# A change to a kernel

A Trainium2 kernel in Tile. Each change is traced through the code before it is run; then its result is given, and at the end why.

## The inputs

From the reference program:

~~~python
D_MODEL = 1024
BATCH = 1
SEQ = 1024
DEPTH = 1
DEC_BATCH = 8
DEC_SEQ = 16
PAST_LEN = 256
CHUNK = 64
EPS = 1e-6
MLA_HEADS = 16
QK_NOPE = 64
QK_ROPE = 32
V_HEAD = 64
Q_LORA = 384
KV_LORA = 256
ROPE_THETA = 10000.0
MLA_SCALE = (QK_NOPE + QK_ROPE) ** -0.5
Q_BLOCK = 128
GM_CHUNK = 128
GM_GROUPS = 8
GM_WIDTH = 1024
GM_GROUP_DIM = GM_WIDTH // GM_GROUPS
N_MEM = 256
MEM_HEADS = 4
MEM_HEAD_DIM = 128
MEM_SCALE = MEM_HEAD_DIM ** -0.5
PEER_HEADS = 8
N_KEYS = 128
N_EXPERTS = N_KEYS * N_KEYS
PEER_TOPK = 16
PEER_QDIM = 256
PEER_HALF = PEER_QDIM // 2
PEER_BLOCK = 128
IN_TOTAL = Q_LORA + KV_LORA + QK_ROPE + 2 * GM_WIDTH + 2 * D_MODEL
kernel_name = 'hybrid_mla_gmlp_peer_stream_step'
~~~

The reference program's inputs, by name, type and shape:

~~~text
x_prompt: float32 [1, 1024, 1024]
x_sample: float32 [8, 16, 1024]
cache_mla_ckv: float32 [1, 8, 256, 256]
cache_mla_krope: float32 [1, 8, 256, 32]
cache_mem_k: float32 [1, 8, 256, 4, 128]
cache_mem_v: float32 [1, 8, 256, 4, 128]
mem_prompt: float32 [1, 256, 1024]
g_mix: float32 [1, 1024]
w_in: float32 [1, 1024, 4768]
g_q_lat: float32 [1, 384]
w_uq: float32 [1, 384, 1536]
g_qn: float32 [1, 64]
g_qr: float32 [1, 32]
g_kv_lat: float32 [1, 256]
g_kr: float32 [1, 32]
w_uk: float32 [1, 256, 1024]
w_uv: float32 [1, 256, 1024]
g_kn: float32 [1, 64]
w_oa: float32 [1, 1024, 1024]
g_gm: float32 [1, 1024]
w_s: float32 [1, 8, 128, 128]
b_s: float32 [1, 8, 128]
w_ob: float32 [1, 1024, 1024]
w_o: float32 [1, 1024, 1024]
g_xattn: float32 [1, 1024]
g_mem: float32 [1, 1024]
w_cq: float32 [1, 1024, 512]
g_cq: float32 [1, 128]
w_ck: float32 [1, 1024, 512]
g_ck: float32 [1, 128]
w_cv: float32 [1, 1024, 512]
w_co: float32 [1, 512, 1024]
g_ffn: float32 [1, 1024]
w_pq: float32 [1, 1024, 2048]
sub_keys: float32 [1, 8, 2, 128, 128]
peer_u: float32 [1, 16384, 1024]
peer_v: float32 [1, 16384, 1024]
~~~

## The kernel

This version passes the check below. Parts that the changes do not touch are left out, as marked.

~~~python
from contextlib import ExitStack
import numpy as np
import concourse.bass as bass
import concourse.bacc as bacc
import concourse.tile as tile
from concourse import mybir
from concourse.bass_utils import run_bass_kernel_spmd
F32 = mybir.dt.float32
F32R = mybir.dt.float32r
BF = mybir.dt.bfloat16
I32 = mybir.dt.int32
U32 = mybir.dt.uint32
AF = mybir.ActivationFunctionType
ALU = mybir.AluOpType
AX = mybir.AxisListType
PSUM = bass.MemoryType.PSUM
DRAM = bass.MemoryType.DRAM
P = 128
D = 1024
SEQ = 1024
NST, STOK, PAST = 8, 16, 256
NTILE = 9
SAMPLE = 8
H = 16
QLAT, KVLAT, ROPE, NOPE, QKD, VH = 384, 256, 32, 64, 96, 64
MH, MD, NMEM = 4, 128, 256
EPS = 1e-6
MLA_SCALE = float(96 ** -0.5)
MEM_SCALE = float(128 ** -0.5)
NEG = -1e30
PAIRS = [(a, 16 // (a + 1)) for a in range(16)]
NCAND = sum(n for _, n in PAIRS)
DENSE = (3, 4, 5, 6)
SUPER = 4
GROUPS = [(0,), (1, 2), (3, 4, 5), (6, 7, 8)]
TMAX = 3 * P
DIAG = 24 + 8 * 32
LAG = 5
A4 = 10
PLAG = (0, 2, 3)
GATHER = 1456.0
ROUTE = 4000.0
DEFER = 6000.0
RPACE = True
NORM = True
POV = 'tr'
TAIL = 7000.0
SCATTER = 4000.0
HURRY = 1.0
BANDWIDTH = 360.0
ET = mybir.EngineType
MANUAL = ()
PACE = True
NOSYNC = mybir.DependencyInfo(mybir.DependencyClass.NoSync, mybir.DependencyReason.DATA)
def pack(w, ncol):
    k, n = w.shape
    return np.ascontiguousarray(w.reshape(k // P, P, n // ncol, ncol).transpose(2, 1, 0, 3))
def cols(v):
    return v.reshape(-1, P).T
def rope_tables():
    inv = (np.float32(10000.0) ** (-np.arange(16, dtype=np.float32) / np.float32(16))).astype(np.float32)
    pos = np.concatenate([np.arange(SEQ), np.tile(PAST + np.arange(STOK), NST)]).astype(np.float32)
    ang = (pos[:, None] * inv[None, :]).astype(np.float32).reshape(NTILE, P, 16).transpose(1, 0, 2)
    c, s = np.cos(ang).astype(np.float32), np.sin(ang).astype(np.float32)
    return np.concatenate([c, c], -1), np.concatenate([-s, s], -1)
def layout(i):
    f = {k: np.asarray(v)[0] if k not in ('x_prompt', 'x_sample', 'mem_prompt') else np.asarray(v)
         for k, v in i.items()}
    a = {}
    a['x'] = np.concatenate([f['x_prompt'].reshape(SEQ, D), f['x_sample'].reshape(P, D)], 0)
    a['mem'] = f['mem_prompt'].reshape(NMEM, D)
    past = f['cache_mla_ckv']
    a['past'] = np.concatenate([past.transpose(0, 2, 1).reshape(NST, 2, P, PAST).transpose(0, 2, 1, 3),
                                past.reshape(NST, 2, P, KVLAT).transpose(0, 2, 1, 3)], 2)
    a['kropeT'] = f['cache_mla_krope'].transpose(0, 2, 1)
    a['cmk'] = f['cache_mem_k'].transpose(2, 3, 0, 1)
    a['cmv'] = f['cache_mem_v'].reshape(NST, 2, P, MH, MD).transpose(3, 2, 0, 1, 4).reshape(MH, P, 16, MD)
    w = f['w_in']
    o = np.cumsum([0, QLAT, KVLAT + ROPE, D, D, D, D])
    a['w_cq_lat'] = w[:, o[0]:o[1]].reshape(2, 4, P, QLAT).transpose(0, 2, 1, 3)
    a['w_ckv'] = w[:, o[1]:o[2]].reshape(2, 4, P, KVLAT + ROPE).transpose(0, 2, 1, 3)
    a['w_zu'] = pack(w[:, o[2]:o[3]], 256)
    a['w_zv'] = pack(w[:, o[3]:o[4]], 256)
    a['w_ga'] = pack(w[:, o[4]:o[5]], 256)
    a['w_gb'] = pack(w[:, o[5]:o[6]], 256)
    uq = f['w_uq'].reshape(QLAT, H, QKD)
    a['w_uq'] = pack(np.concatenate([uq[:, :, :NOPE].reshape(QLAT, -1), uq[:, :, NOPE:].reshape(QLAT, -1)], 1), 512)
    a['w_uk'] = pack(f['w_uk'], 1024)
    a['w_ukT'] = f['w_uk'].reshape(KVLAT, 2, 8 * NOPE).transpose(1, 2, 0).reshape(2, 8, NOPE, KVLAT).transpose(0, 2, 1, 3)
    a['w_uv'] = pack(f['w_uv'], 1024)
    for n in ('w_oa', 'w_ob', 'w_o', 'w_pq', 'w_cq', 'w_ck', 'w_cv'):
        a[n] = pack(f[n], 256)
    a['w_co'] = pack(f['w_co'], 512)
    a['skT'] = f['sub_keys'].transpose(3, 0, 1, 2).reshape(P, 16, P)
    a['wsT'] = f['w_s'].transpose(2, 0, 1)
    a['bs'] = f['b_s'].reshape(1, 8, P)
    a['bs_s'] = np.tile(f['b_s'][:, None, :STOK], (1, NST, 1)).reshape(1, 8, P)
    a['gcol'] = np.concatenate([cols(f[n]) for n in ('g_mix', 'g_xattn', 'g_ffn', 'g_gm', 'g_mem', 'g_q_lat', 'g_cq')], 1)
    a['gqk'] = np.stack([f['g_qn'], f['g_kn']], 1)
    gq, gk = f['g_qr'], f['g_kr']
    sw = lambda v: np.concatenate([v[16:], v[:16]])
    a['grow'] = np.concatenate([gq, sw(gq), gk, sw(gk), f['g_kv_lat'], f['g_ck'], f['g_ffn'], f['g_gm']])[None]
    rc, rs = rope_tables()
    a['rope'] = np.stack([rc, rs], 1)
    ident = np.eye(P, dtype=np.float32)
    blk = np.where(np.arange(P)[:, None] // STOK == np.arange(P)[None] // STOK, 0.0, NEG).astype(np.float32)
    tril = (np.arange(P)[:, None] <= np.arange(P)[None]).astype(np.float32)
    iota = np.tile(np.arange(P, dtype=np.float32)[None], (P, 1))
    a['const'] = np.concatenate([ident, blk, tril, iota], 1)
    a['peer_u'], a['peer_v'] = f['peer_u'], f['peer_v']
    a['uT'] = f['peer_u'].reshape(P, P, 8, P).transpose(0, 3, 2, 1)
    return {k: np.ascontiguousarray(v) for k, v in a.items()}
OUTS = {'y': (SEQ + P, D), 'ckv': (SEQ + P, KVLAT), 'kr': (SEQ + P, ROPE), 'mk': (NMEM, MH * MD),
        'mv': (NMEM, MH * MD), 'vg': (P, D)}
def bc(ap, shape):
    return ap.to_broadcast(shape)
class Net:
    def __init__(self, ctx, tc, A, groups=GROUPS, peer=True, debug=None):
        self.tc, self.nc, self.A = tc, tc.nc, A
        self.groups, self.peer, self.debug = groups, peer, debug
        self.cp = self.pool(ctx, "const", 1)
        self.rt = self.pool(ctx, "experts", 4)
        self.gp = self.pool(ctx, "gather", LAG + 1)
        self.ps = self.pool(ctx, "psum", 2, space=PSUM)
        self.dr = self.pool(ctx, "dram", 1, space=DRAM)
        self.clock = self.gclock = self.rclock = self.tclock = 0.0
        self.busy, self.last = False, None
        self.routes, self.tails, self.ready, self.late = [], [], [], []
        self.stream = self.gathers()
        self.open = self.spread = 0
        self.hurry = 1.0
        self.sclock, self.scatters = 0.0, self.scatter()
    def pool(self, ctx, name, bufs, **k):
        return ctx.enter_context(self.tc.tile_pool(name=name, bufs=bufs, **k))
    def mm(self, out, lhsT, rhs, share=1, **k):
        n = 1
        for d in rhs.shape[1:]:
            n *= d
        self.clock += max(n, 128) * (0.43 if rhs.dtype == F32R else 1.69) / share
        i = self.nc.tensor.matmul(out, lhsT, rhs, **k)
        if self.busy:
            self.after(i)
        else:
            self.last = i
            self.pump()
    def after(self, i):
        if self.last is not None and PACE:
            self.tc.add_manual_dep(i.ins, self.last.ins.name, NOSYNC, reason="pace")
    def tr(self, out, in_):
        self.clock += 110
        i = self.nc.tensor.transpose(out, in_, self.ident)
        if self.busy:
            self.after(i)
    def pump(self):
        if self.busy:
            return
        self.busy = True
        while self.routes and self.rclock <= self.clock:
            self.step_route()
        while self.tails and self.tclock <= self.clock:
            self.step_tail()
        while self.sclock <= self.clock:
            t = next(self.scatters, None)
            if t is None:
                self.sclock = self.clock
                break
            self.sclock += t
        while self.gclock <= self.clock:
            t = next(self.stream)
            if t is None:
                self.gclock = self.clock
                break
            self.gclock += t
        self.busy = False
    def step_route(self):
        t = next(self.routes[0])
        if t is None:
            if not self.tails:
                self.tclock = self.rclock
            self.tails.append(self.routes.pop(0))
        else:
            self.rclock += t
    def step_tail(self):
        try:
            self.tclock += next(self.tails[0]) * self.hurry
        except StopIteration:
            self.tails.pop(0)
    def force_route(self):
        self.busy = True
        if self.routes:
            self.step_route()
            self.clock = max(self.clock, self.rclock)
        else:
            self.step_tail()
            self.clock = max(self.clock, self.tclock)
        self.busy = False
        self.pump()
    def finish_routes(self):
        while self.routes or self.tails:
            self.force_route()
    def finish_scatter(self):
        while self.spread < len(self.dense):
            self.busy = True
            t = next(self.scatters, None)
            self.busy = False
            if t is None and (self.routes or self.tails):
                self.force_route()
            elif t is not None:
                self.clock += t
                self.sclock = self.clock
                self.pump()
    def drain(self):
        self.busy = True
        while next(self.stream) is not None:
            pass
        self.busy = False
    def dma(self, out, in_):
        n = 4
        for d in out.shape:
            n *= d
        self.gclock += n / BANDWIDTH
        return self.nc.sync.dma_start(out, in_)
    store = dma
    def mid(self, name, n=1024):
        return self.a4.tile([P, 1024], F32, name=name, tag="a4")[:, :n]
    def spare(self, name):
        return self.sm.tile([P, 3 * TMAX], F32, name=name, tag="cqT", bufs=1)
    def small(self, name, n, tag, bufs):
        return self.sm.tile([P, n], F32, name=name, tag=tag, bufs=bufs)
    def psum(self, tag, name):
        if tag == "y":
            return self.ps.tile([P, 1024], F32, name=name, tag="y", bufs=1)
        return self.ps.tile([P, 512], F32, name=name, tag=tag, bufs=2)
    def weight(self, key, c):
        src = self.A[key][c]
        k, n = src.shape[1:]
        w = self.wp.tile([P, 2048], F32, name="w", tag="w")
        v = w[:, :k * n].rearrange("p (k n) -> p k n", k=k)
        self.dma(v, src)
        return v
    def rows(self, key, off, n):
        ap = self.A[key]
        return bass.AP(tensor=ap.tensor, offset=ap.offset + off, ap=[[0, P], [1, n]])
    def act_slot(self, name, T, k=8):
        t = self.act.tile([P, 8 * TMAX], F32, name=name, tag="act")
        return t[:, :k * T].rearrange("p (k t) -> p k t", k=k)
    def copy(self, out, in_, **k):
        self.nc.scalar.activation(out, in_, AF.Copy, **k)
    def rstd(self, ss, m):
        nc = self.nc
        r = self.small("rs", 48, "rstd", 6)[:, :m]
        nc.scalar.activation(r, ss, AF.Sqrt, bias=self.eps)
        nc.vector.reciprocal(r, r)
        return r
    def mmN(self, out, xT, i, w, k0=0, start=True, stop=True):
        K = w.shape[1]
        for k in range(K):
            self.mm(out, xT[:, k0 + k, i * P:(i + 1) * P], w[:, k, :],
                    start=start and k == 0, stop=stop and k == K - 1)
    def mmT(self, out, xT, w, nb):
        K = w.shape[1]
        for k in range(K):
            self.mm(out, w[:, k, nb * P:(nb + 1) * P], xT[:, k, :], start=k == 0, stop=k == K - 1)
    def transposes(self, src, parts, dst, scale=None):
        for c in range(0, len(src), 4):
            m = min(4, len(src) - c)
            pt = self.psum("tr", "pt")
            for k in range(m):
                self.tr(pt[:parts, k * P:k * P + P], src[c + k])
            o, s = dst[:, c:c + m, :], pt[:parts, :m * P].rearrange("p (k t) -> p k t", k=m)
            self.copy(o, s) if scale is None else self.copy(o, s, scale=scale)
    def flip(self, x, n):
        xt = x[:, :n * P].rearrange("p (k t) -> p k t", k=n)
        self.transposes([xt[:, k, :] for k in range(n)], P, xt)
        return xt
    def squares(self, ss, x):
        junk = self.mid("junk")
        self.nc.scalar.activation(junk, x, AF.Square, scale=1.0 / 32, accum_out=ss)
    def normT(self, xs, ss, gain, dst, spill=None):
        nc, n = self.nc, len(xs)
        r = self.rstd(ss[:, :n], n)
        for i, x in enumerate(xs):
# ... lines 283 to 286 left out
            for c in range(2):
                pt = self.psum("tr", "pt")
                for k in range(4):
                    self.tr(pt[:, k * P:k * P + P], xn[:, (4 * c + k) * P:(4 * c + k + 1) * P])
                nc.vector.tensor_tensor(dst[:, 4 * c:4 * c + 4, i * P:(i + 1) * P],
                                        pt.rearrange("p (k t) -> p k t", k=4),
                                        bc(gain[:, 4 * c:4 * c + 4, None], [P, 4, P]), op=ALU.mult)
    def head_squares(self, ss, src, heads, d):
        sq = self.mid("sq", heads * d).rearrange("p (h d) -> p h d", h=heads)
        self.nc.scalar.activation(sq, src, AF.Square, scale=float(d) ** -0.5)
        self.nc.vector.reduce_sum(ss, sq, axis=AX.X)
    def rotate(self, out, xn, t, which, heads):
        nc = self.nc
        cg, sg = self.rope[:, which, t, :], self.rope[:, which + 1, t, :]
        tmp = self.small("rtmp", 256, "rtmp", 1)[:, :heads * ROPE].rearrange("p (h r) -> p h r", h=heads)
        nc.vector.tensor_tensor(tmp[:, :, :16], xn[:, :, 16:], bc(sg[:, None, :16], [P, heads, 16]), op=ALU.mult)
        nc.vector.tensor_tensor(tmp[:, :, 16:], xn[:, :, :16], bc(sg[:, None, 16:], [P, heads, 16]), op=ALU.mult)
        nc.vector.tensor_tensor(out, xn, bc(cg[:, None, :], [P, heads, ROPE]), op=ALU.mult)
        nc.vector.tensor_tensor(out, out, tmp, op=ALU.add)
    def setup(self):
        nc, A, cp = self.nc, self.A, self.cp
        const = cp.tile([P, A['const'].shape[1]], F32, name="const")
        self.dma(const, A['const'])
        self.ident, self.blk = const[:, :P], const[:, P:2 * P]
        self.tril, self.iota = const[:, 2 * P:3 * P], const[:, 3 * P:]
        self.eps = cp.tile([P, 1], F32, name="eps")
        nc.vector.memset(self.eps, EPS)
        gcol = cp.tile([P, 44], F32, name="gcol")
# ... lines 315 to 318 left out
        grow = cp.tile([P, 512], F32, name="grow")
        self.dma(grow, self.rows('grow', 0, 512))
        self.g_kv, self.g_ck = grow[:, 128:384], grow[:, 384:512]
        gqk = cp.tile([P, 2], F32, name="gqk")
        self.dma(gqk[:NOPE], A['gqk'])
        self.one = cp.tile([P, 1], F32, name="one")
        nc.vector.memset(self.one, 1.0)
        self.gq = cp.tile([P, 1], F32, name="gq")
# ... lines 327 to 331 left out
        self.diag = cp.tile([P, 4, DIAG], F32, name="diag")
        nc.gpsimd.memset(self.diag, 0.0)
        dt = lambda name, shape: self.dr.tile(shape, F32, name=name)
# ... lines 335 to 340 left out
        self.ed = {t: self.dr.tile([P, 2, P], I32, name=f"ed{t}") for t in range(NTILE)}
        self.x2d = {t: dt(f"x2d{t}", [P, D]) for t in range(NTILE)}
        self.h3d = {t: dt(f"h3d{t}", [P, D]) for t in range(NTILE)}
    def rope_tables(self, tiles):
        n = len(tiles)
        raw = self.mid("rope", 2 * n * ROPE).rearrange("p (a t r) -> p a t r", a=2, t=n)
        self.dma(raw, self.A['rope'][:, :, tiles[0]:tiles[0] + n])
        self.rope = self.small("rope", 4 * 3 * ROPE, "rope", 1)[:, :4 * n * ROPE].rearrange("p (a t r) -> p a t r", a=4, t=n)
        for k in range(4):
            self.nc.vector.tensor_tensor(self.rope[:, k], raw[:, k % 2],
                                         bc(self.g_rope[:, None, 32 * k:32 * k + 32], [P, n, ROPE]), op=ALU.mult)
# ... lines 352 to 375 left out
    def heads_out(self, xas, dst, scale=None):
        for c, xa in enumerate(xas):
            xt = self.mid("xt").rearrange("p (h t) -> p h t", h=8)
            self.transposes([xa[:, h, :] for h in range(8)], QKD, xt[:QKD], scale=scale)
            self.store(dst[:, 8 * c:8 * c + 8], xt[:QKD])
    def key_squares(self, ss, ckT, wk):
        for c in range(2):
            pk = self.psum("mm", "pk")
            for k in range(2):
                self.mm(pk, ckT[:, k, :], wk[:, k, c * 512:(c + 1) * 512], start=k == 0, stop=k == 1)
            self.head_squares(ss[:, 8 * c:8 * c + 8], pk.rearrange("p (h d) -> p h d", h=8), 8, NOPE)
# ... lines 387 to 436 left out
    def inputs(self, tiles):
        ss = self.small("ssx", 4, "ss8", 4)
        xs = []
        for i, t in enumerate(tiles):
            x = self.mid("x")
            self.dma(x, self.A['x'][t * P:(t + 1) * P])
            self.squares(ss[:, i:i + 1], x)
            xs.append(x)
        return xs, ss
    def head(self, tiles, xs, ss):
        hT = self.act_slot("hT", P * len(tiles))
        self.normT(xs, ss, self.gc['mix'], hT)
        return hT
    def latents(self, tiles, hT):
        nc, n = self.nc, len(tiles)
        ss = self.small("ssl", 12, "ssl", 2)
        lat = [self.mid("lat", QLAT + KVLAT + ROPE) for _ in tiles]
# ... lines 454 to 465 left out
    def projections(self, tiles, hT, lat, r):
        nc, A = self.nc, self.A
        n, T = len(tiles), P * len(tiles)
        vgs = self.act_slot("vg", T)
        vg = [vgs.rearrange("p k t -> p (k t)")[:, i * D:(i + 1) * D] for i in range(n)]
        def zv(c):
            w = self.weight('w_zv', c)
            for i in range(n):
                pz = self.psum("mm", "pz")
                self.mmN(pz[:, :256], hT, i, w)
                nc.scalar.activation(vg[i][:, c * 256:(c + 1) * 256], pz[:, :256], AF.Gelu)
# ... lines 477 to 481 left out
        for i, t in enumerate(tiles):
            l = lat[i]
            cq, ck, kr = l[:, :384], l[:, 384:640], l[:, 640:672]
            nc.vector.tensor_scalar(cq, cq, r[:, 3 * i:3 * i + 1], None, op0=ALU.mult)
            pt = self.psum("tr", "pt")
            for k in range(3):
                self.tr(pt[:, k * P:(k + 1) * P], cq[:, k * P:(k + 1) * P])
            nc.vector.tensor_tensor(cqT[:, :, i * P:(i + 1) * P], pt[:, :384].rearrange("p (k t) -> p k t", k=3),
                                    bc(self.gc['q_lat'][:, :, None], [P, 3, P]), op=ALU.mult)
# ... lines 491 to 528 left out
        for i, t in enumerate(tiles):
            if t == SAMPLE:
# ... lines 531 to 534 left out
                self.store(self.own_t, co)
                pt = self.psum("tr", "pt")
                self.tr(pt[:ROPE, :P], krs[:, i, :])
                kt = self.small("krT", 256, "sk", 2)[:ROPE, :P]
                self.copy(kt, pt[:ROPE, :P])
# ... lines 540 to 555 left out
        for c in range(4):
            w = self.weight('w_zu', c)
            for b in range(2):
                pz = self.psum("mm", "pz")
                self.mmT(pz[:, :T], hT, w, b)
                nc.scalar.activation(uT[:, 2 * c + b, :], pz[:, :T], AF.Gelu)
        m = len([t for t in tiles if t != SAMPLE])
        if SAMPLE in tiles:
            i = tiles.index(SAMPLE)
# ... lines 565 to 597 left out
        for c in range(4):
            wg, wo = self.weight('w_gb', c), self.weight('w_ob', c)
            for b in range(2):
                pg, po = self.psum("mm", "pg"), self.psum("mm", "po")
                self.mmT(pg[:, :T], hT, wg, b)
                sg = self.small("sg", TMAX, "row", 2)[:, :T]
                nc.scalar.activation(sg, pg[:, :T], AF.Sigmoid)
                self.mmT(po[:, :T], uT, wo, b)
                nc.vector.tensor_tensor(bT[:, 2 * c + b, :], po[:, :T], sg, op=ALU.mult)
        sa = self.act_slot("sa", T)
        for c in range(4):
            w = self.weight('w_ga', c)
            for b in range(2):
                pg = self.psum("mm", "pg")
                self.mmT(pg[:, :T], hT, w, b)
                nc.scalar.activation(sa[:, 2 * c + b, :], pg[:, :T], AF.Sigmoid)
        return bT, sa
    def softmax(self, chunks, name, pr=None):
        nc = self.nc
        m = self.small("smx", 8, "smx", 8)
        k = len(chunks)
        if pr is None:
            pr = self.mid(name)
# ... lines 621 to 637 left out
    def pipeline(self, units, stages, lags):
        for s in range(len(units) + max(lags)):
            for f, l in zip(stages, lags):
                if 0 <= s - l < len(units):
                    f(units[s - l])
    def attend_prompt(self, tiles, oT, filler):
        nc = self.nc
        ts = [t for t in tiles if t != SAMPLE]
        if not ts:
            return
        n, nk = len(ts), ts[-1] + 1
        st, ld = {}, {}
        def load(hp):
            hs = slice(2 * hp, 2 * hp + 2)
            qt = self.mid("qts").rearrange("p (h t k) -> p h t k", h=2, t=4)
            self.dma(qt[:QKD, :, :n], self.qd[:, hs, ts[0]:nk])
            kt = []
            for h in range(2):
                k = self.mid("kts").rearrange("p (t k) -> p t k", t=8)
                self.dma(k[:QKD, :nk], self.kd[:, 2 * hp + h, :nk])
                kt.append(k)
            vt = self.mid("vts").rearrange("p (t v) -> p t v", t=8)
            self.dma(vt[:, :nk], self.vd[:, :nk, hp * P:(hp + 1) * P])
            ld[hp] = qt, kt, vt
# ... lines 662 to 677 left out
        def flip(u):
            st[u] = self.flip(st[u], ts[u[1]] + 1)
        def values(u):
            hp, i, h = u
            if not h:
                return
            vt, t = ld[hp][2], ts[i]
            po = self.psum(POV, "pov")
            for k in range(t + 1):
                for e in range(2):
                    self.mm(po[64 * e:64 * e + 64, :P], vt[:, k, 64 * e:64 * e + 64], st[hp, i, e][:, k, :], 2,
                            start=k == 0, stop=k == t, tile_position=(0, 64 * e))
            self.copy(oT[:, hp, i * P:(i + 1) * P], po[:, :P])
        def fill(u):
            if u[1:] == (0, 0):
                next(filler, None)
                next(filler, None)
        units = [(hp, i, h) for hp in range(H // 2) for i in range(n) for h in range(2)]
        self.pipeline(units, (fill, scores, flip, values), (0,) + PLAG)
    def masked_q(self, qT, parts):
        s = qT.rearrange("p (g two t) -> p two g t", two=2, t=STOK)
        d = self.qm[:parts].rearrange("p b (g two t) -> p b two g t", two=2, t=STOK)
        for b in range(2):
            self.nc.vector.tensor_copy(d[:, b, b], s[:, b])
    def stream_scores(self, s, k, parts):
        for b in range(2):
            for g in range(4):
                self.mm(s[32 * g:32 * g + 32, :], self.qm[:parts, b, 32 * g:32 * g + 32], k(2 * g + b), 4,
                        start=b == 0, stop=b == 1, tile_position=(0, 32 * g))
    def attend_sample(self, tiles, oT):
        nc, A, rp = self.nc, self.A, self.rpast
        i = tiles.index(SAMPLE)
        oc = self.wp.tile([P, 2048], F32, name="oc", tag="w")[:STOK].rearrange("p (b d) -> p b d", b=NST)
# ... lines 711 to 718 left out
        for half in range(2):
            hs = slice(8 * half, 8 * half + 8)
            wk = self.wp.tile([P, 2048], F32, name="wkT", tag="w").rearrange("p (h d) -> p h d", h=8)
# ... lines 722 to 760 left out
            def scores(b):
                pa, kr, u, tm = st[b]
                s = self.psum("s", "s")[:, :PAST + STOK]
                self.mm(s, qr[:, b].rearrange("p h t -> p (h t)"), kr, start=True, stop=False)
                for c in range(2):
                    self.mm(s[:, c * P:(c + 1) * P], tm[:, c], self.ident, start=False, stop=False)
                self.mm(s[:, PAST:], tm[:STOK, 2], self.ident[:STOK, :STOK], start=False, stop=True)
                self.softmax([s], "pr", u[:, 3 * P:])
            def flip(b):
                pa, kr, u, tm = st[b]
                pr = u[:, 3 * P:]
                pt = self.psum("tr", "pt")
                for c in range(3):
                    w = min(P, PAST + STOK - c * P)
                    self.tr(pt[:w, c * P:c * P + P], pr[:, c * P:c * P + w])
                self.copy(u[:, :2 * P], pt[:, :2 * P])
                self.copy(u[:STOK, 2 * P:3 * P], pt[:STOK, 2 * P:3 * P])
            def values(b):
                pa, kr, u, tm = st[b]
                po = self.psum("mm", "pol")
                for m in range(2):
                    for c in range(3):
                        l, r = (pa[:, 2 + c], tm[:, c]) if c < 2 else (oc[:, b], tm[:STOK, c])
                        self.mm(po[:, m * P:(m + 1) * P], l[:, m * P:(m + 1) * P], r, start=c == 0, stop=c == 2)
                    self.copy(ol[m][:, :, b, :], po[:, m * P:(m + 1) * P].rearrange("p (h t) -> p h t", h=8))
            self.pipeline(list(range(NST)), (values, flip, scores, keys), (3, 2, 1, 0))
            for hp in range(4):
                po = self.psum("tr", "pov")
                for e in range(2):
                    h = 2 * hp + e
# ... lines 791 to 796 left out
    def merge(self, tiles, oT, bT, sa, after):
        nc, A = self.nc, self.A
        n, T = len(tiles), P * len(tiles)
        ahead = self.inputs(after) if after else None
        for c in range(4):
# ... lines 802 to 822 left out
    def residual(self, x, po, c, w, ss):
        xc = x[:, c * w:(c + 1) * w]
        self.nc.vector.tensor_tensor(xc, po[:, :w], xc, op=ALU.add)
        junk = self.sm.tile([P, 512], BF, name="junk", tag="junk", bufs=1)[:, :w]
        self.nc.scalar.activation(junk, xc, AF.Square, scale=1.0 / 32, accum_out=ss)
    def total(self, part, n):
        ss = self.small("ssx", 4, "ss8", 4)
        self.nc.vector.reduce_sum(ss[:, :n], part[:, :n], axis=AX.X)
        return ss
    def cross(self, tiles, xs, ss):
        nc, A = self.nc, self.A
        n, T = len(tiles), P * len(tiles)
        h2T = self.act_slot("h2T", T)
        self.normT(xs, ss, self.gc['xattn'], h2T)
# ... lines 837 to 847 left out
        def load(h):
            k = self.act.tile([P, 8 * TMAX], F32, name="cks", tag="act")[:, :2048].rearrange("p (b k) -> p b k", b=NST)
            self.dma(k, A['cmk'][h])
            v = self.wp.tile([P, 2048], F32, name="cvs", tag="w").rearrange("p (b c v) -> p b c v", b=NST, c=2)
            self.dma(v, A['cmv'][h].rearrange("p (b c) v -> p b c v", b=NST))
            ld[h] = k, v
# ... lines 854 to 865 left out
        def query(i):
            qT = self.mid("xqT", 512).rearrange("p (h t) -> p h t", h=MH)
            self.transposes([qn[i][:, h, :] for h in range(MH)], P, qT, scale=self.gc['cq'])
            qn[i] = qT
# ... lines 870 to 885 left out
        def flip(u):
# ... lines 887 to 891 left out
            nc.vector.memset(st[u], 0.0)
            pt = self.psum("tr", "pt")
            for c in range(2):
                self.tr(pt[:, c * P:(c + 1) * P], pr[:, c * P:(c + 1) * P])
            s5 = pt[:, :256].rearrange("p (c g two t) -> p c two g t", c=2, two=2, t=STOK)
            d5 = st[u].rearrange("p c b (g two t) -> p c b two g t", two=2, t=STOK)
# ... lines 898 to 927 left out
    def top16(self, v, ix, s, w):
        nc = self.nc
        s2 = self.rp.tile([P, P], F32, name="s2", tag="s2", bufs=4)[:, :w]
        i = nc.vector.max(v[:, :8], s)
        if RPACE:
            self.after(i)
        nc.vector.max_index(ix[:, :8], v[:, :8], s)
        nc.vector.match_replace(s2, v[:, :8], s, -3.0e38)
        nc.vector.max(v[:, 8:], s2)
        nc.vector.max_index(ix[:, 8:], v[:, 8:], s2)
    def pre_route(self, tiles, xs, ss):
        nc, A = self.nc, self.A
        T = P * len(tiles)
# ... lines 941 to 943 left out
        def spill(i, xn):
            self.store(self.x2d[tiles[i]], xs[i])
            if self.debug:
                self.store(A['x2'][tiles[i] * P:(tiles[i] + 1) * P], xs[i])
            hh = self.mid("h3")
            nc.vector.tensor_tensor(hh, xn, gf, op=ALU.mult)
            self.store(self.h3d[tiles[i]], hh)
        self.normT(xs, ss, self.gc['ffn'], h3T, spill)
        return h3T
    def route(self, tiles, h3T):
        nc, A = self.nc, self.A
        n, T = len(tiles), P * len(tiles)
        sv = [self.rp.tile([P, 16, 16], F32, name="sv", tag="sv", bufs=3) for _ in tiles]
        si = [self.rp.tile([P, 16, 16], U32, name="si", tag="si", bufs=3) for _ in tiles]
# ... lines 958 to 977 left out
        for i, t in enumerate(tiles):
            sif = self.rp.tile([P, 16, 16], F32, name="sif", tag="sif", bufs=1)
            nc.vector.tensor_copy(sif, si[i])
            cand = self.rp.tile([P, 8, NCAND], F32, name="cand", tag="cand", bufs=1)
            cidx = self.rp.tile([P, 8, NCAND], F32, name="cidx", tag="cidx", bufs=1)
# ... lines 983 to 993 left out
            tv = self.rp.tile([P, 8, 16], F32, name="tv", tag="tv", bufs=1)
            ti = self.rp.tile([P, 8, 16], U32, name="ti", tag="ti", bufs=1)
# ... lines 996 to 999 left out
            tif = self.rp.tile([P, 8, 16], F32, name="tif", tag="tif", bufs=1)
            nc.vector.tensor_copy(tif, ti)
            ef = self.rp.tile([P, 8, 16], F32, name="ef", tag="ef", bufs=1)
            yield TAIL
            for h in range(8):
                oh = self.rp.tile([P, 16, NCAND], F32, name="oh", tag="oh", bufs=1)
# ... lines 1006 to 1012 left out
            eu = self.rp.tile([P, P], I32, name="eu", tag="eu", bufs=1)
            nc.vector.tensor_copy(eu, ef.rearrange("p h k -> p (h k)"))
            ij = []
            if t in self.dense:
                for op, c in ((ALU.logical_shift_right, 7), (ALU.bitwise_and, P - 1)):
                    e = self.rp.tile([P, P], I32, name="eij", tag="ev", bufs=1)
                    nc.vector.tensor_scalar(e, eu, c, None, op0=op)
                    ef2 = self.rp.tile([P, P], F32, name="efij", tag="efij", bufs=1)
                    nc.vector.tensor_copy(ef2, e)
                    yield DEFER
                    pt = self.psum("s", "pt")
                    self.tr(pt[:, :P], ef2)
                    self.pick_out(pt, t, len(ij))
                    ij.append(e)
            else:
                yield DEFER
                pt = self.psum("s", "pt")
                self.tr(pt[:, :P], ef.rearrange("p h k -> p (h k)"))
                ev = self.rp.tile([P, P], I32, name="ev", tag="ev", bufs=1)
                nc.vector.tensor_copy(ev, pt[:, :P])
            g = self.rp.tile([P, 8, 16], F32, name="g", tag="g", bufs=1)
            nc.vector.tensor_tensor(g, tv, bc(tv[:, :, 0:1], [P, 8, 16]), op=ALU.subtract)
            nc.scalar.activation(g, g, AF.Exp)
            sg = self.rp.tile([P, 8], F32, name="sgm", tag="sgm", bufs=1)
            nc.vector.reduce_sum(sg, g, axis=AX.X)
            nc.vector.reciprocal(sg, sg)
            nc.vector.tensor_tensor(g, g, bc(sg[:, :, None], [P, 8, 16]), op=ALU.mult)
            if t in self.dense:
                yield DEFER
                pt = self.psum("s", "pt")
                self.tr(pt[:, :P], g.rearrange("p h k -> p (h k)"))
                self.pick_out(pt, t, 2)
                self.picks.append(t)
            elif self.peer:
                self.store(self.ed[t][:, 0], eu)
                self.store(self.ed[t][:, 1], ev)
                self.store(self.pd[t][:, 2], g.rearrange("p h k -> p (h k)"))
                self.ready.append(t)
            yield 0.0
    def pick_out(self, pt, t, k):
        et = self.rp.tile([P, P], F32, name="ijT", tag="ijT", bufs=1)
        self.copy(et, pt[:, :P])
        self.store(self.pd[t][:, k], et)
    def gather(self, src, idx, name):
        q = self.gp.tile([P, D], F32, name=name, tag="g")
        i = self.nc.gpsimd.indirect_dma_start(out=q, out_offset=None, in_=src,
                                          in_offset=bass.IndirectOffsetOnAxis(ap=idx, axis=0))
        self.after(i)
        return q
    def inner(self, t):
        nc = self.nc
        hx = self.rt.tile([P, D], F32, name="hx", tag="hx", bufs=1)
        self.dma(hx, self.h3d[t])
        e = self.rt.tile([P, 2, P], I32, name="e", tag="e", bufs=2)
        self.dma(e, self.ed[t])
        g = self.rt.tile([P, P], F32, name="gg", tag="gg", bufs=1)
        self.dma(g, self.pd[t][:, 2])
        eu, ev = e[:, 0], e[:, 1]
        dots = self.rt.tile([P, P], F32, name="dots", tag="dots", bufs=2)
        def dot(k, u):
            self.after(nc.vector.tensor_tensor_reduce(u, u, hx, 1.0, 0.0, ALU.mult, ALU.add, accum_out=dots[:, k:k + 1]))
        for k in range(P):
            self.late.append((dot, k, self.gather(self.A['peer_u'], eu[:, k:k + 1], "u")))
            yield
        self.done = t, ev, g, dots
    def weights(self, t, ev, g, dots):
        w = self.rt.tile([P, P], F32, name="wk", tag="wk", bufs=1)
        self.nc.scalar.activation(w, dots, AF.Gelu)
        self.nc.vector.tensor_tensor(w, w, g, op=ALU.mult)
        py = self.psum("y", "py")
        self.tr(py[:, :P], w)
        wt = self.rt.tile([P, P], F32, name="wt", tag="wt", bufs=1)
        self.copy(wt, py[:, :P])
        self.outs.append((t, ev, wt.rearrange("p (q r) -> p q r", q=4), py))
    def outer(self, t, ev, wt, py):
        nc = self.nc
        def place(part):
            dv = self.diag[:, :, 24:].rearrange("p q (r s) -> p q r s", s=32)[:, :, :, 0]
            nc.vector.tensor_copy(dv, wt[:, :, 8 * part:8 * part + 8])
        def add(part, r, q, v):
            o = 24 + 32 * r - (r + 8 * part)
            for c in range(2):
                self.mm(py[32 * q:32 * q + 32, c * 512:(c + 1) * 512], self.diag[:, q, o:o + 32],
                        v[:, c * 512:(c + 1) * 512], 3, start=part + r == 0, stop=part + r == 10,
                        tile_position=(0, 32 * q))
        def finish(x2):
            nc.vector.tensor_tensor(x2, py, x2, op=ALU.add)
            self.store(self.A['y'][t * P:(t + 1) * P], x2)
        for part in range(4):
            self.late.append((place, part))
            for r in range(8):
                for q in range(4):
                    tok = 32 * q + 8 * part + r
                    self.late.append((add, part, r, q, self.gather(self.A['peer_v'], ev[:, tok:tok + 1], "v")))
                    yield
        x2 = self.gp.tile([P, D], F32, name="x2", tag="g")
        self.dma(x2, self.x2d[t])
        self.late.append((finish, x2))
        yield
    def gathers(self):
        self.outs, self.done = [], None
        u = v = None
        while True:
            m = 0
            if self.done and v is None and not self.outs:
                self.late.append((self.weights, *self.done))
                self.done = None
            if u is None and self.ready and not self.done:
                u = self.inner(self.ready.pop(0))
            if u is not None:
                try:
                    next(u)
                    m += 1
                except StopIteration:
                    u = None
                self.settle()
            if v is None and self.outs:
                v = self.outer(*self.outs.pop(0))
            if v is not None:
                try:
                    next(v)
                    m += 1
                except StopIteration:
                    v = None
                self.settle()
            if m:
                yield m * GATHER
            elif u is None and v is None and not self.ready and not self.outs and not self.done:
                if self.late:
                    self.settle(0)
                else:
                    yield None
    def settle(self, lag=None):
        while len(self.late) > (LAG if lag is None else lag):
            f, *a = self.late.pop(0)
            f(*a)
    def scatter(self):
        nc, sp = self.nc, self.rp
        self.gd = {t: self.dr.tile([P, P, P], F32, name=f"gd{t}") for t in self.dense}
        for t in self.dense:
            while t not in self.picks:
                yield None
            pk = sp.tile([P, 3, P], F32, name="pk", tag="pk", bufs=1)
            self.dma(pk, self.pd[t])
            iT, jT, gT = (pk[:, e, :] for e in range(3))
            def build(t0):
                a = sp.tile([P, 4, P], F32, name="sa", tag="sa", bufs=2)
                b = sp.tile([P, 4, P], F32, name="sb", tag="sb", bufs=2)
                for e in range(4):
                    c = slice(t0 + e, t0 + e + 1)
                    nc.vector.tensor_scalar(a[:, e], self.iota, iT[:, c], gT[:, c], op0=ALU.is_equal, op1=ALU.mult)
                    nc.scalar.activation(b[:, e], self.iota, AF.Abs, bias=jT[:, c], scale=-1.0)
                nc.scalar.activation(b, b, AF.Relu, bias=self.one, scale=-1.0)
                return a, b
            ab = build(0)
            yield SCATTER
            for t0 in range(0, P, 4):
                a, b = ab
                if t0 + 4 < P:
                    ab = build(t0 + 4)
                pg = self.psum("s", "pgs")
                for e in range(4):
                    self.mm(pg[:, e * P:(e + 1) * P], a[:, e], b[:, e], start=True, stop=True)
                st = sp.tile([P, 4, P], F32, name="stage", tag="stage", bufs=2)
                self.copy(st, pg.rearrange("p (e j) -> p e j", e=4))
                self.store(self.gd[t][t0:t0 + 4].rearrange("t i j -> i t j"), st)
                yield SCATTER * self.hurry
            self.spread += 1
    def split(self, hi, lo, raw):
        self.copy(hi, raw)
        self.nc.vector.tensor_tensor(lo, raw, hi.bitcast(F32), op=ALU.subtract)
    def dense_layer(self, ctx):
        nc, A = self.nc, self.A
        tiles = self.dense
        n = len(tiles)
        T = n * P
        dp = self.pool(ctx, "dense", 2)
        hh = dp.tile([P, 8, T], F32R, name="hh", bufs=1)
        hl = dp.tile([P, 8, T], F32R, name="hl", bufs=1)
        ys = []
        for i, t in enumerate(tiles):
            x = dp.tile([P, D], F32, name="dx", tag="u", bufs=3)
            self.dma(x, self.h3d[t])
            for c in range(2):
                pt = self.psum("mm", "pt")
                for k in range(4):
                    self.tr(pt[:, k * P:k * P + P], x[:, (4 * c + k) * P:(4 * c + k + 1) * P])
                p3 = pt.rearrange("p (k t) -> p k t", k=4)
                a, b = hh[:, 4 * c:4 * c + 4, i * P:(i + 1) * P], hl[:, 4 * c:4 * c + 4, i * P:(i + 1) * P]
                self.copy(a, p3)
                nc.vector.tensor_tensor(b, p3, a.bitcast(F32), op=ALU.subtract)
            y = dp.tile([P, D], F32, name=f"dy{i}", bufs=1)
            self.dma(y, self.x2d[t])
            ys.append(y)
        held = {}
        def inner(s):
            ph = dp.tile([P, SUPER, T], F32R, name="ph", tag="ph", bufs=2)
            pl = dp.tile([P, SUPER, T], F32R, name="pl", tag="pl", bufs=2)
            for e in range(SUPER):
                blk = s * SUPER + e
                if e % 4 == 0:
                    gs = [dp.tile([P, 4, P], F32, name="dg", tag="dg", bufs=2 * n) for _ in tiles]
                    for i, t in enumerate(tiles):
                        self.dma(gs[i], self.gd[t][:, blk:blk + 4])
                u = dp.tile([P, 8, P], F32, name="u", tag="u", bufs=3)
                self.dma(u, A['uT'][blk])
                uh = dp.tile([P, 8, P], F32R, name="uh", tag="uh", bufs=2)
                ul = dp.tile([P, 8, P], F32R, name="ul", tag="ul", bufs=2)
                self.split(uh, ul, u)
                ps = self.psum("mm", "pu")
                for d in range(8):
                    self.mm(ps[:, :T], uh[:, d, :], hh[:, d, :], start=d == 0, stop=False)
                    self.mm(ps[:, :T], uh[:, d, :], hl[:, d, :], start=False, stop=False)
                for d in range(8):
                    self.mm(ps[:, :T], ul[:, d, :], hh[:, d, :], start=False, stop=d == 7)
                pg = self.psum("tr" if n < 4 else "mm", "pgt")
                for i in range(n):
                    self.tr(pg[:, i * P:(i + 1) * P], gs[i][:, e % 4])
                a = dp.tile([P, T], F32, name="da", tag="da", bufs=2)
                nc.scalar.activation(a, ps[:, :T], AF.Gelu)
                nc.vector.tensor_tensor(a, a, pg[:, :T], op=ALU.mult)
                self.copy(ph[:, e, :], a)
                nc.vector.tensor_tensor(pl[:, e, :], a, ph[:, e, :].bitcast(F32), op=ALU.subtract)
            held[s] = ph, pl
        def outer(s):
            ph, pl = held.pop(s)
            for half in range(2):
                po = [self.psum("s" if i < 2 else "tr", f"pd{i}") for i in range(n)]
                for e in range(SUPER):
                    blk = s * SUPER + e
                    v = dp.tile([P, 512], F32, name="v", tag="v", bufs=4)
                    self.dma(v, A['peer_v'][blk * P:(blk + 1) * P, half * 512:(half + 1) * 512])
                    vh = dp.tile([P, 512], F32R, name="vh", tag="vh", bufs=3)
                    vl = dp.tile([P, 512], F32R, name="vl", tag="vl", bufs=2)
                    self.split(vh, vl, v)
                    for i in range(n):
                        c = slice(i * P, (i + 1) * P)
                        self.mm(po[i], ph[:, e, c], vh, start=e == 0, stop=False)
                        self.mm(po[i], ph[:, e, c], vl, start=False, stop=False)
                        self.mm(po[i], pl[:, e, c], vh, start=False, stop=e == SUPER - 1)
                for i in range(n):
                    y = ys[i][:, half * 512:(half + 1) * 512]
                    nc.vector.tensor_tensor(y, po[i], y, op=ALU.add)
        inner(0)
        for s in range(P // SUPER):
            if s + 1 < P // SUPER:
                inner(s + 1)
            outer(s)
        for i, t in enumerate(tiles):
            self.store(A['y'][t * P:(t + 1) * P], ys[i])
    def mixer(self, ctx):
        self.act = self.pool(ctx, "act", 3)
        self.wp = self.pool(ctx, "w", 3)
        self.a4 = self.pool(ctx, "a4", A4)
        self.sm = self.pool(ctx, "small", 2)
        self.setup()
        groups = [list(g) for g in self.groups]
        hT = self.head(groups[0], *self.inputs(groups[0]))
        lat = self.latents(groups[0], hT)
        for gi, tiles in enumerate(groups):
            after = groups[gi + 1] if gi + 1 < len(groups) else None
            T = P * len(tiles)
            bT, sa = self.projections(tiles, hT, *lat)
            self.finish_routes()
            if gi == 0:
                self.memory()
            oT = self.act_slot("oT", T)
            norms = iter(self.past_norms()) if SAMPLE in tiles else iter(())
            self.attend_prompt(tiles, oT, norms)
            for _ in norms:
                pass
            if SAMPLE in tiles:
                self.attend_sample(tiles, oT)
            xs, ss, hT = self.merge(tiles, oT, bT, sa, after)
            ss = self.cross(tiles, xs, ss)
            if after:
                lat = self.latents(after, hT)
            h3T = self.pre_route(tiles, xs, ss)
            self.rclock = self.clock
            parts = [tiles]
            if not after:
                self.hurry = HURRY
                parts = [[t for t in tiles if t in self.dense], [t for t in tiles if t not in self.dense]]
            for p in filter(None, parts):
                i = tiles.index(p[0])
                self.routes.append(self.route(p, h3T[:, :, i * P:(i + len(p)) * P]))
                self.open += 1
        while self.open:
            self.force_route()
    def run(self):
        self.dense = DENSE if self.peer else ()
        self.picks = []
        with self.tc.manual_schedule(engines=set(MANUAL)) if MANUAL else ExitStack():
            many = len(self.dense) > 3
            with ExitStack() as whole:
                self.rp = self.pool(whole, "route", 4) if many else self.rt
                with ExitStack() as part:
                    self.mixer(part)
                self.finish_scatter()
                if many:
                    self.finish_routes()
            if self.dense:
                with ExitStack() as part:
                    self.dense_layer(part)
            self.drain()
def build(nc, tc, A, **k):
    with ExitStack() as ctx:
        Net(ctx, tc, A, **k).run()
def kernel(**inputs):
    a = layout(inputs)
    nc = bacc.Bacc("TRN2", target_bir_lowering=False, num_devices=1)
    A = {n: nc.dram_tensor(n, v.shape, F32, kind="ExternalInput").ap() for n, v in a.items()}
    for n, s in OUTS.items():
        A[n] = nc.dram_tensor(n, s, F32, kind="ExternalOutput").ap()
    with tile.TileContext(nc) as tc:
        build(nc, tc, A)
    r = run_bass_kernel_spmd(nc, [a], core_ids=[0])
    o = r.results[0]
    y, ckv, kr = o['y'], o['ckv'], o['kr']
    return (y[:SEQ].reshape(1, SEQ, D), y[SEQ:].reshape(NST, STOK, D),
            ckv[:SEQ].reshape(1, 1, SEQ, KVLAT), kr[:SEQ].reshape(1, 1, SEQ, ROPE),
            o['mk'].reshape(1, 1, NMEM, MH, MD), o['mv'].reshape(1, 1, NMEM, MH, MD),
            ckv[SEQ:].reshape(1, NST, STOK, KVLAT), kr[SEQ:].reshape(1, NST, STOK, ROPE),
            o['vg'].reshape(1, NST, STOK, D))
~~~

## The check

Each version is built for the chip and then run in the instruction-level simulator with its race detector on. The run must end, and the outputs must be finite and agree with the reference within bounds. A version can fail by a data race, a semaphore race, a deadlock, NaN or inf, wrong values, a read of memory that it has not written, or a refusal by the build. The simulator fills memory that was never written with NaN and refuses most reads of bytes that still belong to an earlier tile. Tile gives a tile its slot at its first write; tiles of one tag take their slots in the order in which the code first writes them, while other ready work may be reordered; a deadlock over slots is found when the kernel is built.

## Change 1, to the kernel above

~~~diff
--- before.py
+++ after.py
@@ -42,6 +42,8 @@
 ROUTE = 4000.0
 DEFER = 6000.0
 RPACE = True
+MANY = False
+GB = 4
 NORM = True
 POV = 'tr'
 TAIL = 7000.0
@@ -1210,10 +1212,10 @@
             pl = dp.tile([P, SUPER, T], F32R, name="pl", tag="pl", bufs=2)
             for e in range(SUPER):
                 blk = s * SUPER + e
-                if e % 4 == 0:
-                    gs = [dp.tile([P, 4, P], F32, name="dg", tag="dg", bufs=2 * n) for _ in tiles]
+                if e % GB == 0:
+                    gs = [dp.tile([P, GB, P], F32, name="dg", tag="dg", bufs=2 * n) for _ in tiles]
                     for i, t in enumerate(tiles):
-                        self.dma(gs[i], self.gd[t][:, blk:blk + 4])
+                        self.dma(gs[i], self.gd[t][:, blk:blk + GB])
                 u = dp.tile([P, 8, P], F32, name="u", tag="u", bufs=3)
                 self.dma(u, A['uT'][blk])
                 uh = dp.tile([P, 8, P], F32R, name="uh", tag="uh", bufs=2)
@@ -1227,7 +1229,7 @@
                     self.mm(ps[:, :T], ul[:, d, :], hh[:, d, :], start=False, stop=d == 7)
                 pg = self.psum("tr" if n < 4 else "mm", "pgt")
                 for i in range(n):
-                    self.tr(pg[:, i * P:(i + 1) * P], gs[i][:, e % 4])
+                    self.tr(pg[:, i * P:(i + 1) * P], gs[i][:, e % GB])
                 a = dp.tile([P, T], F32, name="da", tag="da", bufs=2)
                 nc.scalar.activation(a, ps[:, :T], AF.Gelu)
                 nc.vector.tensor_tensor(a, a, pg[:, :T], op=ALU.mult)
@@ -1303,7 +1305,7 @@
         self.dense = DENSE if self.peer else ()
         self.picks = []
         with self.tc.manual_schedule(engines=set(MANUAL)) if MANUAL else ExitStack():
-            many = len(self.dense) > 3
+            many = MANY
             with ExitStack() as whole:
                 self.rp = self.pool(whole, "route", 4) if many else self.rt
                 with ExitStack() as part:
~~~

### Trace

1. Hunks in order.
   - Constants: `MANY = False` and `GB = 4` are added.
   - `inner` of `dense_layer`: `4` becomes `GB` in the test, in tag `dg` (shape `[P, GB, P]`, `bufs=2 * n`) and in the slice of `self.gd[t]`.
   - The transpose reads `gs[i][:, e % GB]`.
   - `run`: `many = len(self.dense) > 3` becomes `many = MANY`. This decides which pool `self.rp` is, and whether `finish_routes()` runs before `dense_layer`.

2. `GB`: does any index move? `SUPER` is 4, so e is 0..3. `e % 4` and `e % GB` agree, as do `blk:blk + 4` and `blk:blk + GB`. For s=0 the blocks are 0..3, for s=16 64..67, and for s=31 124..127. `dg` stays 4*128*4 = 2048 bytes with 8 slots. These hunks have no effect.

3. `many`: `DENSE = (3, 4, 5, 6)` has length 4, so the old value was True and the new one is False. Before, `self.rp` was `self.pool(whole, "route", 4)`, and `whole` closed before `dense_layer` opened "dense". Now `self.rp` is `self.rt`, the "experts" pool entered on the outer `ctx`, which lives until `Net.run` has returned. Every route and scatter tag therefore stays allocated beside "dense".

4. Do tags collide in the joined pool? The `rt` tags are hx, e, gg, dots, wk and wt. The printed `rp` tags are s2, sv, si, sif, cand, cidx, tv, ti, tif, ef, oh, eu, ev, efij, g, sgm, ijT, pk, sa, sb and stage. No printed name is shared, and the "g" of `gather` is in pool `gp`. Part of `route` is left out.

5. Is the mixer phase larger? "route" already lived beside "act", "w", "a4" and "small" there. The same bytes now sit in "experts", so that phase does not grow.

6. Does the dense phase fit? Bytes per partition of "dense", with T = 512:
   - hh + hl: 2*16384 = 32768
   - u: 3*4096 = 12288
   - dy0..dy3: 16384
   - ph + pl: 4*8192 = 32768
   - dg: 8*2048 = 16384
   - uh + ul: 4*4096 = 16384
   - da: 2*2048 = 4096
   - v, vh, vl: 9*2048 = 18432
   - Sum: 149504.

7. Pools on the outer `ctx`:
   - gather: 6*4096 = 24576
   - experts' own tags: hx 4096, e 2048, gg 512, dots 1024, wk 512, wt 512 = 8704
   - const, printed part: const 2048, grow 2048, diag 4480, gcol 192, and four tiny tiles at 32 each = 8896.
   
   With dense this gives 149504 + 24576 + 8704 + 8896 = 191680, the old dense-phase load, which lies below 208 KiB = 212992. That agrees with the earlier version passing.

8. Newly retained tags:
   - s2: 4*512 = 2048
   - sv and si: 3*1024 each = 6144
   - sif: 1024
   - cand and cidx: `NCAND` is 16+8+5+4+3+2+2+2+8 = 50, so 1600 each = 3200
   - tv, ti, tif, ef: 2048
   - oh: 16*50*4 = 3200
   - eu, ev, efij, g, ijT: 2560; sgm: 32
   - pk: 1536; sa, sb, stage: 3*4096 = 12288.
   
   The sum is 34080, without whatever the left-out lines of `route` add.

9. Total: 191680 + 34080 = 225760 bytes. The Trainium skill's SBUF page gives 224 KiB active per partition on trn2, less 16 KiB for the software descriptor rings, so about 212992 usable. The kernel issues `gpsimd.indirect_dma_start`, so that carveout is in use. The excess is 12768 bytes, and the left-out lines can only raise it. Could the route slots be given back early? Each is a tag of a pool whose context encloses `dense_layer`, so its space stays with that pool.

10. Second effect: without `finish_routes()`, tails of tiles 7 and 8 can run from `pump` inside `outer`, where `po` holds both "s" slots. Does a cycle follow? If pumped after po[1]'s first write, the tail's `psum("s", "pt")` waits for the add that reads po[0]. That add needs only later matmuls, and no pumped instruction is a `self.last` they depend on. If pumped between po[0] and po[1], `pt` is released by its copy. No cycle appears in the printed lines.

11. Are tails lost? `self.drain()` loops only over `self.stream`. Tile 7 or 8 would miss its output if its tail had not finished by then, but thousands of dense matmuls advance the clock past the tails' few yields. This is secondary.

12. Ranking: the space overflow is a sum of static sizes, holds on every schedule and is met while the kernel is built, before any simulation. The forecast is a refusal for lack of SBUF when the "dense" pool's tiles are placed.

Verdict before the run: the build refuses it (chance of passing: 8 in 100).

### Result

The version was refused by the build.

~~~text
ValueError: Not enough space for pool "dense" with 146 kb per partition, max_allocated=0 in MemoryType.SB. There was 133.375 kb per partition left
  Pool allocated at kernel.py:136
  line 1330, in kernel: build(nc, tc, A)
  line 1321, in build: with ExitStack() as ctx:
~~~

## Trying a fix

Steps 3 and 9 found it: `many = MANY` with False keeps route tags; "dense" needs 146 kb, 133.375 remain, 12.625 short. Scatter's `pk`, `sa`, `sb`, `stage`, 13824 bytes or 13.5 kb, are dead after `finish_scatter`; their own pool in `whole` supplies the gap, keeping `MANY`.

~~~diff
--- before.py
+++ after.py
@@ -1150,5 +1150,5 @@
             f(*a)
     def scatter(self):
-        nc, sp = self.nc, self.rp
+        nc, sp = self.nc, self.sp
         self.gd = {t: self.dr.tile([P, P, P], F32, name=f"gd{t}") for t in self.dense}
         for t in self.dense:
@@ -1309,4 +1309,5 @@
             with ExitStack() as whole:
                 self.rp = self.pool(whole, "route", 4) if many else self.rt
+                self.sp = self.pool(whole, "scatter", 4)
                 with ExitStack() as part:
                     self.mixer(part)
~~~

The scatter pool closes before "dense" opens, leaving 133.375 + 13.5 = 146.875 kb for 146, a margin of 0.875 kb. The mixer phase holds the same tags as before. The generator reads `self.sp` only at its first step, and `finish_scatter` ends its tile use before the pool closes. A remaining risk is the tails of tiles 7 and 8 competing for "s" slots during the dense layer, though many likely finish during the scatter steps. Chance of passing: 85 in 100.

The patched version passed the check.

The run confirms that the build now finds room and that the outputs agree with four dense tiles and `MANY = False`; the patched version was not run on a chip. The patch cures the fault for the check. It gives up no buffer and no part of the change, but leaves a margin of only 0.875 kb. Whether the last tails ran inside `dense_layer` is not shown, so that overlap is unproven.

## Why change 1 failed

The rule comes from the message and the code: a pool must fit beside every pool still open. Before the change, `len(self.dense) > 3` was True for four dense tiles, so the route and scatter tags lay in a pool on `whole`, which closed ahead of `dense_layer`. The shortfall is 160 bytes more than the trace's excess.

On a chip. The build refuses this version, so no program exists and nothing reaches a chip.

The trace in hindsight. The trace reached the real cause. Steps 3, 6, 8 and 9 decided it, and their sums hold on recounting. The excess of 12768 bytes was stated as a floor, and the true shortfall is 12928.

Step 10 (no cycle found) and step 11 (tails finish in time) rested on partly hidden `route` lines and on clock estimates, and the refused build stopped too early to test either. The patched version keeps `MANY = False` and still skips `finish_routes()`. It passed with four dense tiles, so on that version neither a deadlock nor a lost output occurred. The run does not show where the tails of tiles 7 and 8 fell.

To carry over. When a flag moves tiles from a pool that closes early to one on an outer context, add up those tiles in bytes against every pool opened later, at the sizes the current tile count gives.
